# Adaptive-norm modulation at the start of the index projection: part of the shift-chunk sums moved from the Vector engine to TensorE products

A Trainium2 kernel in raw Bass, reviewed for correctness before it was run.

## The reference

~~~python
import math
import jax, jax.numpy as jnp
from jax import lax
import numpy as np
D_MODEL = 1024
BATCH = 1
SEQ = 2048
DEPTH = 1
CHUNK = 64
Q_BLOCK = 128
A_HEADS = 4
A_DH = D_MODEL // 16
B_HEADS = 8
B_DH = D_MODEL // 16
IDX_HEADS = 16
IDX_DH = 64
TOPK_MAX = 256
D_FF = 4 * D_MODEL
EPS = 1e-6
D_MIX = A_HEADS * 2 * A_DH + B_HEADS * B_DH
IN_SIZES = (A_HEADS * 2 * A_DH, A_HEADS * 2 * A_DH, A_HEADS * 2 * A_DH,
            B_HEADS * B_DH, B_DH, B_DH,
            IDX_HEADS * IDX_DH, IDX_DH, IDX_HEADS)
N_IN = sum(IN_SIZES)
kernel_name = "hybrid_diffattn_dsa_adaln_block"
def rmsnorm(x, g):
    xf = x.astype(jnp.float32)
    y = xf * lax.rsqrt(jnp.mean(xf * xf, axis=-1, keepdims=True) + EPS)
    return y.astype(x.dtype) * g
def alibi_slopes(n):
    return jnp.asarray(2.0 ** (-8.0 * np.arange(1, n + 1, dtype=np.float32) / n), dtype=jnp.float32)
def chunk_allowed(q_pos, k_pos):
    return k_pos[None, :] < (q_pos[:, None] // CHUNK + 1) * CHUNK
def split_columns(proj):
    offsets = []
    acc = 0
    for size in IN_SIZES[:-1]:
        acc += size
        offsets.append(acc)
    return jnp.split(proj, offsets, axis=-1)
def diff_attention_block(q1, q2, k1, k2, v, lam, lam_init, subln_g, q_pos, slopes):
    L = k1.shape[1]
    k_pos = jnp.arange(L, dtype=jnp.int32)
    dist = jnp.abs(q_pos[:, None] - k_pos[None, :]).astype(jnp.float32)
    bias = jnp.where(chunk_allowed(q_pos, k_pos)[None],
                     -slopes[:, None, None] * dist[None], -jnp.inf)
    scale = A_DH ** -0.5
    s1 = jnp.einsum('bqhd,bkhd->bhqk', q1, k1).astype(jnp.float32) * scale + bias
    s2 = jnp.einsum('bqhd,bkhd->bhqk', q2, k2).astype(jnp.float32) * scale + bias
    attn = jax.nn.softmax(s1, axis=-1) - lam.astype(jnp.float32) * jax.nn.softmax(s2, axis=-1)
    o = jnp.einsum('bhqk,bkhv->bqhv', attn.astype(v.dtype), v)
    o = rmsnorm(o, subln_g) * (1.0 - lam_init)
    return o.reshape(o.shape[0], o.shape[1], -1)
def dsa_block(q, k, v, q_idx, k_idx, w_idx, q_pos, slopes, topk):
    L = k.shape[1]
    k_pos = jnp.arange(L, dtype=jnp.int32)
    rel = jax.nn.relu(jnp.einsum('bqhd,bkd->bqhk', q_idx, k_idx))
    score = jnp.einsum('bqh,bqhk->bqk', w_idx, rel).astype(jnp.float32)
    score = jnp.where(chunk_allowed(q_pos, k_pos)[None], score, -jnp.inf)
    kk = min(topk, L)
    top_val, top_idx = lax.top_k(score, kk)
    valid = top_val > -jnp.inf
    k_sel = jax.vmap(lambda kb, ib: kb[ib])(k, top_idx)
    v_sel = jax.vmap(lambda vb, ib: vb[ib])(v, top_idx)
    logits = jnp.einsum('bqhd,bqkd->bhqk', q, k_sel).astype(jnp.float32) * (B_DH ** -0.5)
    dist = jnp.abs(q_pos[None, :, None] - top_idx).astype(jnp.float32)
    logits = logits - slopes[None, :, None, None] * dist[:, None]
    logits = jnp.where(valid[:, None], logits, -jnp.inf)
    p = jax.nn.softmax(logits, axis=-1)
    o = jnp.einsum('bhqk,bqkd->bqhd', p.astype(v_sel.dtype), v_sel)
    return o.reshape(o.shape[0], o.shape[1], -1)
def setup_inputs(seed: int = 0) -> dict:
    key = jax.random.key(seed)
    ks = jax.random.split(key, 16)
    nrm = jax.random.normal
    f32 = jnp.float32
    return {
        "x": nrm(ks[0], (BATCH, SEQ, D_MODEL), f32),
        "c": nrm(ks[1], (BATCH, D_MODEL), f32),
        "norm1_g": 1.0 + 0.02 * nrm(ks[2], (DEPTH, D_MODEL), f32),
        "norm2_g": 1.0 + 0.02 * nrm(ks[3], (DEPTH, D_MODEL), f32),
        "w_ada": nrm(ks[4], (DEPTH, D_MODEL, 6 * D_MODEL), f32) * D_MODEL ** -0.5,
        "b_ada": 0.02 * nrm(ks[5], (DEPTH, 6 * D_MODEL), f32),
        "w_in": nrm(ks[6], (DEPTH, D_MODEL, N_IN), f32) * D_MODEL ** -0.5,
        "lam_q1": 0.1 * nrm(ks[7], (DEPTH, A_DH), f32),
        "lam_k1": 0.1 * nrm(ks[8], (DEPTH, A_DH), f32),
        "lam_q2": 0.1 * nrm(ks[9], (DEPTH, A_DH), f32),
        "lam_k2": 0.1 * nrm(ks[10], (DEPTH, A_DH), f32),
        "subln_g": 1.0 + 0.02 * nrm(ks[11], (DEPTH, 2 * A_DH), f32),
        "w_out": nrm(ks[12], (DEPTH, D_MIX, D_MODEL), f32) * D_MIX ** -0.5,
        "w_ff1": nrm(ks[13], (DEPTH, D_MODEL, D_FF), f32) * D_MODEL ** -0.5,
        "w_ff2": nrm(ks[14], (DEPTH, D_FF, D_MODEL), f32) * D_FF ** -0.5,
        "final_g": 1.0 + 0.02 * nrm(ks[15], (D_MODEL,), f32),
    }
def reference(x, c, norm1_g, norm2_g, w_ada, b_ada, w_in, lam_q1, lam_k1, lam_q2, lam_k2,
              subln_g, w_out, w_ff1, w_ff2, final_g):
    B, S, _ = x.shape
    topk = min(TOPK_MAX, S // 4)
    slopes_a = alibi_slopes(A_HEADS)
    slopes_b = alibi_slopes(B_HEADS)
    pos = jnp.arange(S, dtype=jnp.int32)
    cond = jax.nn.silu(c)
    for l in range(DEPTH):
        lam_init = 0.8 - 0.6 * math.exp(-0.3 * l)
        mod = jnp.einsum('bd,de->be', cond, w_ada[l]) + b_ada[l]
        sh1, sc1, g1, sh2, sc2, g2 = [m[:, None, :] for m in jnp.split(mod, 6, axis=-1)]
        h = rmsnorm(x, norm1_g[l]) * (1.0 + sc1) + sh1
        proj = jnp.einsum('bsd,de->bse', h, w_in[l])
        aq, ak, av, bq, bk, bv, iq, ik, iw = split_columns(proj)
        aq = aq.reshape(B, S, A_HEADS, 2, A_DH)
        ak = ak.reshape(B, S, A_HEADS, 2, A_DH)
        av = av.reshape(B, S, A_HEADS, 2 * A_DH)
        bq = bq.reshape(B, S, B_HEADS, B_DH)
        iq = iq.reshape(B, S, IDX_HEADS, IDX_DH)
        iw = iw * (IDX_HEADS * IDX_DH) ** -0.5
        lam = (jnp.exp(jnp.sum(lam_q1[l] * lam_k1[l])) - jnp.exp(jnp.sum(lam_q2[l] * lam_k2[l]))
               + lam_init)
        blocks = []
        for i in range(S // Q_BLOCK):
            q0, q_end = i * Q_BLOCK, (i + 1) * Q_BLOCK
            q_pos = pos[q0:q_end]
            oa = diff_attention_block(aq[:, q0:q_end, :, 0], aq[:, q0:q_end, :, 1],
                                      ak[:, :q_end, :, 0], ak[:, :q_end, :, 1], av[:, :q_end],
                                      lam, lam_init, subln_g[l], q_pos, slopes_a)
            ob = dsa_block(bq[:, q0:q_end], bk[:, :q_end], bv[:, :q_end],
                           iq[:, q0:q_end], ik[:, :q_end], iw[:, q0:q_end],
                           q_pos, slopes_b, topk)
            blocks.append(jnp.concatenate([oa, ob], axis=-1))
        mix = jnp.concatenate(blocks, axis=1)
        x = x + g1 * jnp.einsum('bsm,md->bsd', mix, w_out[l])
        h2 = rmsnorm(x, norm2_g[l]) * (1.0 + sc2) + sh2
        ff = jnp.einsum('bsf,fd->bsd',
                        jnp.square(jax.nn.relu(jnp.einsum('bsd,df->bsf', h2, w_ff1[l]))), w_ff2[l])
        x = x + g2 * ff
    return rmsnorm(x, final_g)
_drawn_inputs = setup_inputs
def setup_inputs(seed=0):
    import zlib
    import numpy as np
    out = dict(_drawn_inputs(seed))
    spreads = {}
    factors = {'norm2_g': 10.555,
     'lam_q1': 37.576,
     'lam_k1': 59.432,
     'lam_q2': 33.307,
     'lam_k2': 53.107,
     'subln_g': 7.725,
     'final_g': 7.947}
    for name, (base, spread) in spreads.items():
        noise = np.random.default_rng([zlib.crc32(name.encode()), seed]).standard_normal(out[name].shape)
        drawn = base * np.exp(spread * noise) if base else spread * noise
        out[name] = __import__('jax').numpy.asarray(drawn.astype(out[name].dtype))
    for name, factor in factors.items():
        out[name] = (out[name] * factor).astype(out[name].dtype)
    return out
~~~

## The kernel before

This version passed the check below.

Parts that the change does not touch are left out, as marked.

~~~python
import math
from contextlib import ExitStack
import concourse.bass as bass
from concourse import mybir
F32 = mybir.dt.float32
F32R = mybir.dt.float32r
I32 = mybir.dt.int32
U8 = mybir.dt.uint8
I8 = mybir.dt.int8
ALU = mybir.AluOpType
ACT = mybir.ActivationFunctionType
AX = mybir.AxisListType
P = 128
SEQ = 2048
DM = 1024
KT = DM // P
FF = 4 * DM
NB = SEQ // P
GT = 512
NG = SEQ // GT
DH = 64
A_HEADS, B_HEADS, I_HEADS = 4, 8, 16
N_IN = 3280
CT = (N_IN + P - 1) // P
LAST_COLS = N_IN - (CT - 1) * P
R_AQ, R_AK, R_AV, R_BQ, R_BK, R_BV, R_IQ, R_IK, R_IW = 0, 512, 1024, 1536, 2048, 2112, 2176, 3200, 3264
TOPK = min(256, SEQ // 4)
EPS = 1e-6
LAM_INIT = 0.8 - 0.6 * math.exp(0.0)
BIG = 1e30
SLOPE_A = [2.0 ** (-8.0 * (h + 1) / A_HEADS) for h in range(A_HEADS)]
SLOPE_B = [2.0 ** (-8.0 * (h + 1) / B_HEADS) for h in range(B_HEADS)]
IW_SCALE = (I_HEADS * DH) ** -0.5
TOPK_ROUNDS = 24
SHIFT_EXP = -12.0 * math.log(2.0)
SCH = 1024
QU = 3
TR = 3
PT = 3
INDEX_SLACK = 0.0636
REST_FROM, REST_PACE, ROUNDS, INDEX_MASK = 132.07, 8.185, -26.461, 168.05
INDEX_PLACES = dict(index=-10.95, relu=-518.06, add=-25.25, chain0=-91.79, chain1=-87.39, keep=-319.67, split=239.2,
                    lo=191.27, mm=29.75, evac=-79.21, evac_lo=-185.88, store=-387.22, kept_mask=-566.03,
                    weights=-221.42, vload=-82.91, ahead=56.8, vturn=-270.56, vcopy=-9.75)
ATT_SLACK = 0.1614
SCORES_AHEAD = 0.22
PLACES = dict(score=0.03, read=-3.29, exp=66.07, combine=-2.58, turn=-0.11, turned=-79.89, pv=0.26, out=-108.45,
              back=-88.77, backed=66.65, bias=38.40, search=-35.69, fetch=-21.49, keep=31.52, store=-45.68,
              chosen=29.67)
SEARCHES, ROUND = {12: 218.07, 13: 629.63, 14: 200.49, 15: 228.54}, -2.25
MASK_AT, MASK_STEP = 6.84, -26.95
INDEX_TILES = [17, 18, 19, CT - 1, 20, 21, 22, 23, 24]
assert sorted(INDEX_TILES) == list(range(R_IQ // P, CT))
SPLIT = 12
def bc(ap, n=P):
    return ap.partition_broadcast(n)
class Scratch:
    def __init__(self, nc):
        def t(name, shape):
            return nc.dram_tensor("dram_" + name, shape, F32, kind="Internal").ap()
# ... lines 61 to 65 left out
        self.masks = nc.dram_tensor("dram_masks", [NB, P, SEQ], U8, kind="Internal").ap()
# ... lines 67 to 71 left out
KEY_TILES = [*range(R_AK // P, R_AK // P + 4), R_BK // P, CT - 1]
# ... lines 73 to 82 left out
class Keep:
    def __init__(self, nc, ctx):
        def sb(name, shape, dt=F32):
            return ctx.enter_context(nc.sbuf_tensor(name, shape, dt))
# ... lines 87 to 99 left out
class Early:
    def __init__(self, nc, over):
        def sb(name, shape, dt=F32):
            return over.enter_context(nc.sbuf_tensor("early_" + name, shape, dt))
# ... lines 104 to 107 left out
        self.second = sb("second", [P, SEQ])
        self.queries = sb("queries", [P, QU, 2, 2, 2, P], F32R)
        self.diagonal = sb("diagonal", [P, GT])
        self.low = sb("low", [P, GT])
        self.ka = sb("ka", [P, 2 * A_HEADS, SEQ], F32R)
        self.rank = sb("rank", [P, SEQ])
        self.rank_kept = None
        self.ranks_kept = 0
def index_projection(nc, keep, scr, x, w_in, ht_hi, ht_lo, xt_first, ada_first, lamt, w_early, rest, c, norm1_g, norm2_g, w_ada, b_ada,
                     lam_q1, lam_k1, lam_q2, lam_k2):
    EC = 6 * DM // GT
    FIRST_CHUNKS = (2, 3, 0, 1)
    CHUNKS = FIRST_CHUNKS + tuple(range(4, EC))
    KH = KT // 2
    B_SH1, B_SC1, B_G1, B_SH2, B_SC2, B_G2 = range(0, 6 * KT, KT)
    VEC, TURNED = 64, 256
    ada_view = w_ada[0].rearrange("(p k) e -> p k e", k=KT)
    w_view = w_in[0].rearrange("(k p) e -> p k e", p=P)
    x_view = x[0].rearrange("(g t p) d -> g p t d", p=P, t=GT // P)
    TG = GT // P
    EV = 2
    WS = 3
    PB = 3
    EARLY = 3
    ADA_FROM = EARLY * NG - 2
    NI = len(INDEX_TILES)
    def stored_by(n):
        return sum(16 * stores_of(INDEX_TILES[order[m][0]]) for m in range(n % EV, n, EV))
    order = [(i, g) for g in range(NG) for i in range(EARLY)]
    order += [(i, g) for i in range(EARLY, NI) for g in range(NG)]
    through = [1 + max(n for n, (i, _) in enumerate(order) if i == tile) for tile in range(NI)]
    with ExitStack() as ctx:
        def sb(name, shape, dt=F32):
            return ctx.enter_context(nc.sbuf_tensor(name, shape, dt))
        def sem(name):
            return ctx.enter_context(nc.semaphore(name))
        xt_second = sb("xt", [P, TG, DM])
        ada = sb("ada_w", [P, 2, KH, GT])
        acc = sb("ada_sums", [P, 2, GT])
        vec = sb("ada_vectors", [P, P])
        vcol = sb("ada_vector_cols", [P, P])
        mcol = sb("ada_cols", [P, KT])
        gcol = sb("gate_cols", [P, P])
        grow = sb("gate_rows", [2 * KT, P])
        ccol = sb("ccol", [P, KT])
        ecol = sb("ecol", [P, KT])
        cond = sb("cond", [P, KT])
        ones = sb("ones", [P, 2])
        lamj = sb("lamj", [P, DH])
# ... lines 157 to 166 left out
        tps = ctx.enter_context(nc.psum_tensor("tps", [P, 4, GT], F32))
        ps = ctx.enter_context(nc.psum_tensor("ps", [P, PB, GT], F32))
        cps = ctx.enter_context(nc.psum_tensor("col_psum", [P, GT], F32))
# ... lines 170 to 185 left out
        s_ehi = sem("s_evac_hi")
        s_elo = sem("s_evac_lo")
        s_st = [sem(f"s_stored{n}") for n in range(EV)]
        s_sc = sem("s_scales")
        s_c = sem("s_c_in")
        s_lin = sem("s_lam_in")
        s_vec = sem("s_vectors_in")
        s_exp = sem("s_c_exp")
        s_lam = sem("s_lam")
        s_id = sem("s_ident")
        s_ones = sem("s_ones")
        s_ada = [[sem(f"s_ada{at}_in{n}") for n in range(2)] for at in range(len(FIRST_CHUNKS))]
        s_rest = [sem(f"s_ada_rest_in{n}") for n in range(2)]
        s_acc = sem("s_ada_summed")
        s_col = sem("s_ada_cols")
        s_vt = sem("s_vectors_turned")
        s_v = sem("s_dve_step")
        s_cols = sem("s_norm1_cols")
        s_gc = sem("s_gate_cols")
        s_gt = sem("s_gates_turned")
        s_gr = sem("s_gate_rows")
        s_gate = sem("s_gate_out")
        s_rw = sem("s_rest_first_in")
        s_rwh = sem("s_rest_first_hi")
        def xt(g):
            return xt_second if g % 2 else xt_first
        def ada_in(at, h):
            if at in (1, 2, 3):
                return ada_first[:, at - 1, h * KH:(h + 1) * KH, :]
            return ada[:, h]
        def junk(g):
# ... lines 217 to 224 left out
        with nc.Block(no_gpsimd_drain=True) as block:
            @block.gpsimd
            def _(pool):
# ... lines 228 to 233 left out
                def load_ada(at):
                    for h in range(2):
                        pool.wait_ge(s_acc, KT * (at - 1) + KH * (h + 1))
                        e = CHUNKS[at]
                        pool.dma_start(ada[:, h], ada_view[:, h * KH:(h + 1) * KH, e * GT:(e + 1) * GT]).then_inc(s_rest[h], 16)
                nc.gpsimd.memset(keep.ident[:], 0.0).then_inc(s_id, 1)
                pool.wait_ge(s_id, 1)
# ... lines 241 to 265 left out
            def _(sp):
                sp.dma_start(ccol[:], c.rearrange("o (p k) -> p (o k)", k=KT)).then_inc(s_c, 16)
                for at, e in enumerate(FIRST_CHUNKS):
                    if at == 2:
                        sp.dma_start(xt(0)[:], x_view[0]).then_inc(s_x[0], 16)
                    for h in range(2):
                        sp.dma_start(ada_in(at, h), ada_view[:, h * KH:(h + 1) * KH, e * GT:(e + 1) * GT]
                                     ).then_inc(s_ada[at][h], 16)
                for i in (1, 2):
                    tile = INDEX_TILES[i]
# ... lines 276 to 287 left out
            def _(act):
# ... lines 289 to 296 left out
                def evac(n):
# ... lines 298 to 300 left out
                    if INDEX_TILES[order[n][0]] == CT - 1:
                        act.wait_ge(s_sc, 2)
                        e = nc.scalar.activation(ev_hi[:, n % EV, :], ps[:, n % PB, :], ACT.Copy, scale=scale[:])
                    else:
                        e = nc.scalar.activation(ev_hi[:, n % EV, :], ps[:, n % PB, :], ACT.Copy)
                    e.then_inc(s_ehi, 1)
                def squares(g, tiles):
                    act.wait_ge(s_x[g % 2], 16 * (g // 2 + 1))
                    if g == 1:
                        act.wait_ge(s_acc, 2 * KT)
                    for t in tiles:
                        if g or t:
# ... lines 313 to 350 left out
                for g in range(1, NG):
                    evac(EARLY * (g - 1))
                    first_parts(g, range(0, KH))
                    if g + 1 < NG:
                        squares(g + 1, range(0, 2))
                    evac(EARLY * g - 2)
                    first_parts(g, range(KH, KT))
                    if g + 1 < NG:
                        squares(g + 1, range(2, TG))
# ... lines 360 to 371 left out
            def _(dve):
# ... lines 373 to 376 left out
                def evac(n):
                    dve.wait_ge(s_ehi, n + 1)
                    by = scale[:] if INDEX_TILES[order[n][0]] == CT - 1 else 1.0
                    nc.vector.scalar_tensor_tensor(out=ev_lo[:, n % EV, :], in0=ps[:, n % PB, :], scalar=by,
                                                   in1=ev_hi[:, n % EV, :].bitcast(F32),
                                                   op0=ALU.mult, op1=ALU.subtract).then_inc(s_elo, 1)
                    if ada_after(n) is not None:
                        for h in range(2):
                            ada_sums(ada_after(n), h)
                step = [0]
                def then(ins):
                    step[0] += 1
                    ins.then_inc(s_v, 1)
                    dve.wait_ge(s_v, step[0])
                def ada_sums(at, h, between=None):
                    if at < 4:
                        dve.wait_ge(s_ada[at][h], 16)
                    else:
                        dve.wait_ge(s_rest[h], 16 * (at - 3))
                    if h == 0 and at >= 2:
                        dve.wait_ge(s_col, at - 1)
                    for k in range(h * KH, (h + 1) * KH):
                        if between and k == (h + 1) * KH - 2:
                            between()
                        if k == 0:
                            ins = nc.vector.tensor_scalar(acc[:, at % 2, :], ada_in(at, h)[:, k % KH, :], cond[:, k:k + 1], None,
                                                          ALU.mult)
                        else:
                            dve.wait_ge(s_acc, KT * at + k)
                            ins = nc.vector.scalar_tensor_tensor(out=acc[:, at % 2, :], in0=ada_in(at, h)[:, k % KH, :],
                                                                 scalar=cond[:, k:k + 1], in1=acc[:, at % 2, :],
                                                                 op0=ALU.mult, op1=ALU.add)
                        ins.then_inc(s_acc, 1)
                def sums_of(block, dst):
                    return nc.vector.tensor_tensor(dst, cps[:, block:block + KT], vcol[:, block:block + KT], ALU.add)
                def norm_cols(n, scale_block, shift_block, done):
                    dve.wait_ge(s_col, done)
                    then(sums_of(scale_block, mcol[:]))
                    nc.vector.scalar_tensor_tensor(out=keep.cols[:, 2 * n, :], in0=mcol[:], scalar=1.0,
                                                   in1=vcol[:, (6 + n) * KT:(7 + n) * KT], op0=ALU.add, op1=ALU.mult)
                    return sums_of(shift_block, keep.cols[:, 2 * n + 1, :])
                nc.vector.memset(ones[:], 1.0).then_inc(s_ones, 1)
                nc.vector.memset(vec[DH:P, :], 0.0).then_inc(s_ones, 1)
                nc.vector.memset(gcol[:], 0.0).then_inc(s_ones, 1)
                nc.vector.memset(scale[0:DH], 1.0).then_inc(s_sc, 1)
                nc.vector.memset(scale[DH:P], IW_SCALE).then_inc(s_sc, 1)
                dve.wait_ge(s_exp, 1)
                then(nc.vector.tensor_scalar(ecol[:], ecol[:], 1.0, None, ALU.add))
                then(nc.vector.reciprocal(ecol[:], ecol[:]))
                then(nc.vector.tensor_tensor(cond[:], ccol[:], ecol[:], ALU.mult))
                def lambdas():
                    dve.wait_ge(s_lin, 64)
# ... lines 429 to 448 left out
                def activations(g):
                    for k in range(KT + 1):
                        n = g * KT + k
                        if g == 0 and k == 1:
                            split_w(0)
                        if k == KH:
                            if g:
                                evac(EARLY * g - 2)
# ... lines 457 to 469 left out
                ada_sums(0, 0)
                dve.wait_ge(s_vt, 1)
                nc.vector.tensor_copy(vcol[:], cps[:, VEC:VEC + P])
                ada_sums(0, 1)
                lambdas()
                for h in range(2):
                    ada_sums(1, h)
                dve.wait_ge(s_exp, 2)
                nc.vector.scalar_tensor_tensor(out=keep.neg_lam[:], in0=lams[:, 3:4], scalar=-LAM_INIT,
                                               in1=lams[:, 2:3], op0=ALU.add, op1=ALU.subtract)
                ada_sums(2, 0)
                variance(0)
                ada_sums(2, 1, lambda: inverse(0))
                for h in range(2):
                    ada_sums(3, h)
                norm_cols(0, B_SC1, B_SH1, 4).then_inc(s_cols, 1)
                dve.wait_ge(s_cols, 1)
                activations(0)
                split_w(2)
                norms(1)
                for g in range(1, NG):
                    evac(EARLY * (g - 1))
                    activations(g)
                    if g + 1 < NG:
                        norms(g + 1)
                    evac(EARLY * g - 1)
                split_w(EARLY)
                dve.wait_ge(s_sc, 2)
                for n in range(EARLY * NG - EARLY, len(order)):
                    evac(n)
                    i, g = order[n]
                    if i >= EARLY and g == 0 and i + 1 < NI:
                        split_w(i + 1)
                    if n == len(order) - 3:
# ... lines 504 to 508 left out
                        dve.wait_ge(s_gt, 1)
                        nc.vector.tensor_copy(grow[:], cps[0:2 * KT, TURNED:TURNED + P]).then_inc(s_gr, 1)
            @block.tensor
            def _(pe):
                def unit(n, i, g):
                    if n >= PB:
                        pe.wait_ge(s_elo, n - PB + 1)
                    m = 0
                    for k in range(KT):
                        if i == 0:
                            pe.wait_ge(s_hl, KT * g + k + 1)
                        for a, b in ((w_hi, ht_hi), (w_hi, ht_lo), (w_lo, ht_hi)):
                            mm = nc.tensor.matmul(ps[:, n % PB, :], a[:, i % WS, k, :], b[:, g, k, :],
                                                  start=(m == 0), stop=(m == 3 * KT - 1))
                            m += 1
                    mm.then_inc(s_mm, 1)
                def turn(g, part, halves=(0, 1)):
                    pe.wait_ge(s_xn, TG * (g + 1))
                    first = part * KT // 2
                    for k in range(first + halves[0] * KT // 4, first + (halves[-1] + 1) * KT // 4):
                        n = g * KT + k
                        if n >= 4:
                            pe.wait_ge(s_uo if k % 2 else s_ue, (n - 4) // 2 + 1)
                        for t in range(TG):
                            tr = nc.tensor.transpose(tps[:, k % 4, t * P:(t + 1) * P],
                                                     xt(g)[:, t, k * P:(k + 1) * P], keep.ident[:])
                        tr.then_inc(s_tp, 1)
                def columns(at):
                    pe.wait_ge(s_acc, KT * (at + 1))
                    for j in range(GT // P):
                        col = CHUNKS[at] * (GT // P) + j
                        mm = nc.tensor.matmul(cps[:, col:col + 1], acc[:, at % 2, j * P:(j + 1) * P], ones[:, 0:1],
                                              start=True, stop=True)
                    mm.then_inc(s_col, 1)
                pe.wait_ge(s_id, 2)
                pe.wait_ge(s_vec, 48)
                pe.wait_ge(s_ones, 3)
                nc.tensor.matmul(cps[:, VEC:VEC + P], vec[:], keep.ident[:], start=True, stop=True).then_inc(s_vt, 1)
                for at in range(3):
                    columns(at)
                turn(0, 0, (0,))
                columns(3)
                turn(0, 0, (1,))
                turn(0, 1)
                for n, (i, g) in enumerate(order):
                    if ada_after(n - 3) is not None:
                        columns(ada_after(n - 3))
                    if n == len(order) - 1:
                        pe.wait_ge(s_gc, 1)
                        nc.tensor.matmul(cps[:, TURNED:TURNED + P], gcol[:], keep.ident[:], start=True,
                                         stop=True).then_inc(s_gt, 1)
                    if i < EARLY:
                        if g == 0:
                            pe.wait_ge(s_wlo, i + 1)
                        unit(n, i, g)
                        part = i - 1 if g == 0 else i
                        if g + 1 < NG and part in (0, 1):
# ... lines 566 to 570 left out
REST_TILES = list(range(INDEX_TILES[0]))
FULL_TILES = range(R_AV // P, R_AV // P + 4)
IQU = 3
EARLY_KEYS, EARLY_UNITS = 7, 3
FIRST_LOADS = 10.0
class Engines:
    SEEN = dict(PE=0.055, ACT=0.037, DVE=0.035, Q=0.1)
    WINDOW, RISES, FALLS = 3.413, 0.87, 0.42
# ... lines 579 to 586 left out
    def run(self, job, begin):
        cost = job.cost
        if job.engine == "PE":
# ... lines 590 to 598 left out
            self.before = job
            while begin >= self.window + self.WINDOW:
                self.close_window()
            if self.half:
                cost *= 2
            at, end = begin, begin + cost
            while end > self.window + self.WINDOW:
                self.used += self.window + self.WINDOW - max(at, self.window)
                self.close_window()
# ... lines 608 to 620 left out
def indexing_streams():
    streams = dict(index=[], relu=[], add=[], chain0=[], chain1=[], keep=[], split=[], lo=[], mm=[], evac=[], evac_lo=[],
                   store=[], kept_mask=[], weights=[], vload=[], ahead=[], vturn=[], vcopy=[])
    def put(stream, job):
# ... lines 625 to 629 left out
    for k, b in enumerate(range(2, NB)):
# ... lines 631 to 652 left out
        if b >= SPLIT:
            freed.append(put("keep", Step("keep", "Q", 0.55, 4.0, k + 1, [(add, 0.0)], block=b, k=k, n=n)))
            continue
        chain = f"chain{k % 2}"
        more = dict(block=b, k=k)
# ... lines 658 to 679 left out
    for i, tile in enumerate(REST_TILES):
        weights = []
        if i:
            after = [(loaded, 0.0)] + ([(units[4 * (i - 1) - 1], 0.0)] if i >= 2 else [])
            split = put("split", Step("split", "ACT", 0.946, 0.12, REST_FROM + REST_PACE * (i - 1.5), after, tile=tile, n=i))
            lows.append(put("lo", Step("lo", "DVE", 1.135, 0.09, REST_FROM + REST_PACE * (i - 1.5), [(split, 0.0)],
                                       tile=tile, n=i)))
# ... lines 687 to 759 left out
def indexing(nc, keep, scr, w_in, ht_hi, ht_lo, rest, before, early):
# ... lines 761 to 770 left out
    with ExitStack() as ctx:
        def sb(name, shape, dt=F32):
            return ctx.enter_context(nc.sbuf_tensor(name, shape, dt))
        def sem(name):
            return ctx.enter_context(nc.semaphore(name))
# ... lines 776 to 796 left out
        sps = ctx.enter_context(nc.psum_tensor("isps", [P, 2, SCH], F32))
        ps = ctx.enter_context(nc.psum_tensor("r_ps", [P, 4, GT], F32))
# ... lines 799 to 826 left out
        TK_NT, TK_N, TK_G, TK_R, TK_LO, TK_HI, TK_NEED, TK_T = range(8)
# ... lines 828 to 830 left out
        with nc.Block(no_gpsimd_drain=True) as block:
# ... lines 832 to 850 left out
            def _(pool):
# ... lines 852 to 904 left out
                for job in plan:
# ... lines 906 to 921 left out
                    elif job.kind == "keep":
                        pool.wait_ge(s_acc, job.n)
                        length = P * (job.block + 1)
                        pool.dma_start(scr.ranks[job.block - SPLIT, :, 0:length],
# ... lines 926 to 1017 left out
            def _(act):
# ... lines 1019 to 1022 left out
                for job in plan:
                    if job.kind == "relu":
                        act.wait_ge(s_qk, job.n + 1)
                        if job.n >= 2:
                            act.wait_ge(s_acc, job.n - 1)
                        nc.scalar.activation(spare[:, job.n % 2, 0:job.width], sps[:, job.n % 2, 0:job.width],
                                             ACT.Relu).then_inc(s_relu, 1)
# ... lines 1030 to 1037 left out
                    elif job.kind == "vcopy":
# ... lines 1039 to 1041 left out
                        else:
                            to = early.vb[:, 8 * (job.n - NB):8 * (job.n - NB) + 8, :].rearrange("p n d -> p (n d)")
                        nc.scalar.activation(to, ps[:, job.n % 4, :], ACT.Copy).then_inc(s_vout, 1)
                    elif job.kind == "split":
                        act.wait_ge(s_w, 16 * job.n)
# ... lines 1047 to 1062 left out
            def _(dve):
                step = [0]
                def mark(ins):
                    step[0] += 1
                    ins.then_inc(s_v, 1)
                    return step[0]
                def then(ins):
                    dve.wait_ge(s_v, mark(ins))
                before.wait(dve)
                nc.vector.memset(scale[:], 1.0).then_inc(s_sc, 1)
# ... lines 1073 to 1095 left out
                for job in plan:
# ... lines 1097 to 1101 left out
                    if job.kind == "add":
# ... lines 1103 to 1108 left out
                        if job.head == 0:
                            if job.block - 3 >= SPLIT:
                                dve.wait_ge(s_kept[job.k % 3], 16 * ((job.block - 3 - SPLIT) // 3 + 1))
                            nc.vector.tensor_scalar(dst, got, w, None, ALU.mult).then_inc(s_acc, 1)
                        else:
                            dve.wait_ge(s_acc, job.n - job.chunks + 1)
                            nc.vector.scalar_tensor_tensor(out=dst, in0=got, scalar=w, in1=dst,
                                                           op0=ALU.mult, op1=ALU.add).then_inc(s_acc, 1)
                    elif job.kind == "start":
                        dve.wait_ge(s_acc, job.n)
                        searched[q] = mark(nc.vector.tensor_reduce(col(TK_R), row, AX.X, ALU.max, apply_absolute_value=True))
                    elif job.kind == "steps":
                        dve.wait_ge(s_v, searched[q])
                        then(nc.vector.tensor_scalar(col(TK_R).bitcast(I32), col(TK_R).bitcast(I32), 0x7F800000, None,
                                                     ALU.bitwise_and))
# ... lines 1124 to 1143 left out
                    elif job.kind == "mask":
# ... lines 1145 to 1154 left out
                        elif job.part == 1:
                            dve.wait_ge(s_v, searched[q])
                            if job.k:
                                dve.wait_ge(s_mask, job.k)
# ... lines 1159 to 1161 left out
                        elif job.part == 2:
                            dve.wait_ge(s_v, searched[q])
                            searched[q] = mark(nc.vector.tensor_tensor_scan(out=row, data0=tied, data1=tied, initial=0.0,
                                                                            op0=ALU.add, op1=ALU.max))
                        elif job.part == 3:
                            dve.wait_ge(s_v, searched[q])
                            searched[q] = mark(nc.vector.scalar_tensor_tensor(out=tied, in0=row, scalar=col(TK_NEED), in1=tied,
                                                                              op0=ALU.is_le, op1=ALU.mult))
                        else:
                            dve.wait_ge(s_v, searched[q])
                            nc.vector.tensor_tensor(under, under, tied, ALU.subtract).then_inc(s_mask, 1)
                    elif job.kind == "lo":
# ... lines 1174 to 1183 left out
SETS = FF // 2 // P
WOPS = 8
RING = 4
def output_mlp(nc, keep, scr, late, block, done, x, subln_g, w_out, w_ff1, w_ff2, final_g, out):
    FIRST, LAST = -2, NB + 1
    LOOP, LOOP_END = 4, NB - 8
    HALF = SEQ // 2
    HF = FF // 2
    D2 = DM // 2
    KH = KT // 2
    NS = 2 * SETS
    PER = NS // 2
    PAIRS = HF // (2 * P)
    STAGES = (P_A11, P_S1, P_S2, P_A12, P_S3, P_S4, P_A22)
    NT = HALF // P
    B_X, B_Z, B_Y, B_W = range(4)
# ... lines 1200 to 1215 left out
    LOWS = ((P_A11, P_S2, P_S1, P_S3, P_A12, P_S4, P_A22), (P_S1, P_A11, P_S2, P_S3, P_A12, P_S4, P_A22))
    SUMS = {P_S1: 1, P_S3: 2, P_S2: 3, P_S4: 4}
    ON_ACT = (0, 1, PER - 2, PER - 1, PER, PER + 1)
    w1_view = w_ff1[0].rearrange("(k p) f -> p k f", p=P)
    with ExitStack() as ctx:
        def sb(name, shape, dt=F32):
            return ctx.enter_context(nc.sbuf_tensor(name, shape, dt))
        def sem(name):
            return late.enter_context(nc.semaphore(name))
        with ExitStack() as one:
            def sb1(name, shape, dt=F32):
                return one.enter_context(nc.sbuf_tensor(name, shape, dt))
# ... lines 1228 to 1235 left out
        with ExitStack() as two:
            def sb2(name, shape, dt=F32):
                return two.enter_context(nc.sbuf_tensor(name, shape, dt))
# ... lines 1239 to 1251 left out
        with ExitStack() as zero:
            def sb0(name, shape, dt=F32):
                return zero.enter_context(nc.sbuf_tensor(name, shape, dt))
# ... lines 1255 to 1273 left out
        with ExitStack() as copied:
            copied.enter_context(nc.sbuf_tensor("before_s4", [P, 4 * DM + DM + 4 * DM + 8 * DM + 20 * DM], F32))
            s2_copy = copied.enter_context(nc.sbuf_tensor("s2_copy", [P, 4, KH, P], F32))
        with ExitStack() as banks:
            ps = banks.enter_context(nc.psum_tensor("m_ps", [P, 8, GT], F32))
        mps = ctx.enter_context(nc.psum_tensor("mps", [P, DM], F32))
        ops = ctx.enter_context(nc.psum_tensor("ops", [P, 2, DM], F32))
        hps = ctx.enter_context(nc.psum_tensor("hps", [P, DM], F32))
# ... lines 1282 to 1562 left out
        def _(act):
# ... lines 1564 to 1610 left out
            def first_copy(n):
# ... lines 1612 to 1614 left out
                if n:
                    act.wait_ge(c_c, 5 * (n - 1) + 4)
                nc.scalar.activation(tmp[:, 0], ps[:, 3 * (n % 2)], ACT.Copy).then_inc(c_p1, 1)
            def relu(n):
                act.wait_ge(c_p, ran[n, 2])
# ... lines 1620 to 1623 left out
                if n:
                    act.wait_ge(c_a, 8 * n)
                    act.wait_ge(q_a[P_A11], 16 * n)
                nc.scalar.activation(act_in[:, P_A11], ps[:, 3 * (n % 2)], ACT.Relu).then_inc(c_re, 1)
                if n in ON_ACT:
                    act.wait_ge(c_re, n + 1)
# ... lines 1630 to 1750 left out
            for ii in range(7):
# ... lines 1752 to 1756 left out
                for t in range(NT):
                    if ii == 0:
                        act.wait_ge(c_bk, t + 1)
                        if t == 0:
                            for op in range(7):
                                act.wait_ge(q_a[op], 16 * NS)
                            act.wait_ge(c_a, 8 * NS)
                        nc.scalar.activation(total[:, B_X, t, :], ps[:, t], ACT.Copy).then_inc(c_x, 1)
                    if t == 2:
                        prep(c0 + PAIRS)
# ... lines 1767 to 1776 left out
        def _(dve):
# ... lines 1778 to 1893 left out
            def w1_sums12(n):
# ... lines 1895 to 1898 left out
                if n:
                    dve.wait_ge(c_wl, made[n - 1, 3])
                nc.vector.tensor_tensor(tt[:, 0], raw[:, 0:KH, 1], raw[:, 0:KH, 0], ALU.subtract).then_inc(c_wt, 1)
                dve.wait_ge(c_wt, 4 * n + 1)
                nc.vector.tensor_tensor(tt[:, 1], raw[:, KH:KT, 1], tt[:, 0], ALU.subtract).then_inc(c_wt, 1)
            def w1_sum3(n):
                if n >= NS:
                    return
                raw = wr[:, n % 2]
                nc.vector.tensor_tensor(raw[:, 0:KH, 1], raw[:, KH:KT, 1], raw[:, 0:KH, 1], ALU.subtract).then_inc(c_wt, 1)
            def w1_sum4(n):
                raw = wr[:, n % 2]
                dve.wait_ge(c_wt, 4 * n + 2)
                dve.wait_ge(c_wl, made[n, 0])
                nc.vector.tensor_tensor(raw[:, 0:KH, 0], raw[:, KH:KT, 0], tt[:, 1], ALU.subtract).then_inc(c_wt, 1)
            def w1_low(n, j):
                if n >= NS:
# ... lines 1916 to 2205 left out
        def _(pe):
            def turn_mix(t, other):
# ... lines 2208 to 2213 left out
                tr.then_inc(s_mt, 1)
            def products(t, slot, half, between=None):
                n = 0
                for k in range(KT):
# ... lines 2218 to 2340 left out
MIX_BEFORE = (1, 1, 4, 2, 2, 2)
MASK_PARTS = 5
# ... lines 2343 to 2581 left out
def attention(nc, keep, scr, late, block, early, spent):
# ... lines 2583 to 2585 left out
    with ExitStack() as ctx:
        def sb(name, shape, dt=F32):
            return ctx.enter_context(nc.sbuf_tensor(name, shape, dt))
        def sem(name):
            return late.enter_context(nc.semaphore(name))
# ... lines 2591 to 2612 left out
        sps = ctx.enter_context(nc.psum_tensor("sps", [P, 2, SCH], F32))
        tps = ctx.enter_context(nc.psum_tensor("tps2", [P, TR, GT], F32))
        ops = ctx.enter_context(nc.psum_tensor("ops2", [P, 2 * P], F32))
# ... lines 2616 to 2639 left out
        TK_NT, TK_N, TK_G, TK_R, TK_LO, TK_HI, TK_NEED, TK_T = range(8)
# ... lines 2641 to 2847 left out
        def _(dve):
            step = [0]
            def mark(ins):
                step[0] += 1
                ins.then_inc(s_v, 1)
                return step[0]
            def then(ins):
                dve.wait_ge(s_v, mark(ins))
            then(nc.vector.tensor_tensor(table[:, SEQ - P:SEQ], table[:, SEQ - P:SEQ], early.diagonal[:, P:2 * P],
                                         ALU.min))
# ... lines 2858 to 2869 left out
            for job in plan:
# ... lines 2871 to 2878 left out
                elif job.kind == "steps":
                    n = job.length
                    dve.wait_ge(s_v, searched)
                    then(nc.vector.tensor_scalar(col(TK_R).bitcast(I32), col(TK_R).bitcast(I32), 0x7F800000, None,
                                                 ALU.bitwise_and))
# ... lines 2884 to 2903 left out
                elif job.kind == "mask":
# ... lines 2905 to 2917 left out
                    elif job.part == 1:
                        dve.wait_ge(s_v, searched)
                        nc.vector.tensor_scalar(col(TK_NEED), col(TK_N), float(TOPK - n), None, ALU.add)
                        searched = mark(nc.vector.scalar_tensor_tensor(out=tied, in0=row, scalar=col(TK_LO), in1=under,
                                                                       op0=ALU.is_ge, op1=ALU.mult))
                    elif job.part == 2:
                        dve.wait_ge(s_v, searched)
                        searched = mark(nc.vector.tensor_tensor_scan(out=row, data0=tied, data1=tied, initial=0.0,
                                                                     op0=ALU.add, op1=ALU.max))
                    elif job.part == 3:
                        dve.wait_ge(s_v, searched)
                        searched = mark(nc.vector.scalar_tensor_tensor(out=tied, in0=row, scalar=col(TK_NEED), in1=tied,
                                                                       op0=ALU.is_le, op1=ALU.mult))
                    else:
                        dve.wait_ge(s_v, searched)
                        nc.vector.tensor_tensor(under, under, tied, ALU.subtract).then_inc(s_mask, 1)
                elif job.kind == "bias":
# ... lines 2935 to 3002 left out
def hybrid_block(nc, x, c, norm1_g, norm2_g, w_ada, b_ada, w_in, lam_q1, lam_k1, lam_q2, lam_k2,
                 subln_g, w_out, w_ff1, w_ff2, final_g, out):
    scr = Scratch(nc)
    with ExitStack() as ctx:
        keep = Keep(nc, ctx)
        first = nc.free_semaphores[0]
        with ExitStack() as over:
            over.enter_context(nc.sbuf_tensor("first_high_group", [P, KT, GT], F32))
            w_early = over.enter_context(nc.sbuf_tensor("w_early", [P, 2, KT, P], F32))
            over.enter_context(nc.sbuf_tensor("before_last_group", [P, 2 * KT * GT - 2 * KT * P - 4 * DH], F32))
            lamt = over.enter_context(nc.sbuf_tensor("lamt", [P, 4, DH], F32))
            xt_first = over.enter_context(nc.sbuf_tensor("xt_first", [P, GT // P, DM], F32))
            over.enter_context(nc.sbuf_tensor("first_low_group", [P, KT, GT], F32))
            ada_first = over.enter_context(nc.sbuf_tensor("ada_first", [P, 3, KT, GT], F32))
        with ExitStack() as over:
            early = Early(nc, over)
        with ExitStack() as inner:
            ht_hi = inner.enter_context(nc.sbuf_tensor("ht_hi", [P, NG, KT, GT], F32R))
            ht_lo = inner.enter_context(nc.sbuf_tensor("ht_lo", [P, NG, KT, GT], F32R))
            with ExitStack() as over:
                rest = Rest(over.enter_context(nc.sbuf_tensor("r_w_raw", [P, KT, P], F32)),
                            over.enter_context(nc.sbuf_tensor("r_w_hi", [P, 2, KT, P], F32R)),
                            over.enter_context(nc.sbuf_tensor("r_w_lo", [P, 2, KT, P], F32R)))
# ... lines 3026 to 3032 left out
_INS = ["x", "c", "norm1_g", "norm2_g", "w_ada", "b_ada", "w_in", "lam_q1", "lam_k1", "lam_q2", "lam_k2",
        "subln_g", "w_out", "w_ff1", "w_ff2", "final_g"]
def kernel(**inputs):
# ... lines 3036 to 3040 left out
    for name in _INS:
        a = np.ascontiguousarray(inputs[name])
        arrays[f"in_{name}"] = a
        args.append(nc.dram_tensor(f"in_{name}", a.shape, mybir.dt.from_np(a.dtype), kind="ExternalInput").ap())
    args.append(nc.dram_tensor("out_0", (1, SEQ, DM), F32, kind="ExternalOutput").ap())
# ... lines 3046 to 3049 left out
~~~

## The change

The Vector engine's weighted sums over `w_ada` gate the first normalised group. For the two shift chunks (`at` 2 and 3), the terms k = 3, 6 and 7 are therefore taken off it and computed on the idle TensorE. Each is a product of the raw weight slice with `cond[:, k:k+1]`, accumulated in eight unused columns of the last `ps` bank. The Vector engine adds these columns into the bias columns `vcol` before `norm_cols`, and its `s_acc` steps are widened so that every existing wait keeps its value. `columns(3)` also moves ahead of the first transposes.

~~~diff
--- before.py
+++ after.py
@@ -119,9 +119,10 @@
     FIRST_CHUNKS = (2, 3, 0, 1)
     CHUNKS = FIRST_CHUNKS + tuple(range(4, EC))
     KH = KT // 2
     B_SH1, B_SC1, B_G1, B_SH2, B_SC2, B_G2 = range(0, 6 * KT, KT)
-    VEC, TURNED = 64, 256
+    VEC, TURNED, PART = 64, 256, 384
+    BY_PRODUCTS = (3, 6, 7)
     ada_view = w_ada[0].rearrange("(p k) e -> p k e", k=KT)
     w_view = w_in[0].rearrange("(k p) e -> p k e", p=P)
     x_view = x[0].rearrange("(g t p) d -> g p t d", p=P, t=GT // P)
     TG = GT // P
@@ -197,8 +198,9 @@
         s_ada = [[sem(f"s_ada{at}_in{n}") for n in range(2)] for at in range(len(FIRST_CHUNKS))]
         s_rest = [sem(f"s_ada_rest_in{n}") for n in range(2)]
         s_acc = sem("s_ada_summed")
         s_col = sem("s_ada_cols")
+        s_part = sem("s_ada_part_cols")
         s_vt = sem("s_vectors_turned")
         s_v = sem("s_dve_step")
         s_cols = sem("s_norm1_cols")
         s_gc = sem("s_gate_cols")
@@ -394,10 +396,13 @@
                     else:
                         dve.wait_ge(s_rest[h], 16 * (at - 3))
                     if h == 0 and at >= 2:
                         dve.wait_ge(s_col, at - 1)
+                    split = 2 <= at < 4
                     for k in range(h * KH, (h + 1) * KH):
-                        if between and k == (h + 1) * KH - 2:
+                        if split and k in BY_PRODUCTS:
+                            continue
+                        if between and k == KH + 1:
                             between()
                         if k == 0:
                             ins = nc.vector.tensor_scalar(acc[:, at % 2, :], ada_in(at, h)[:, k % KH, :], cond[:, k:k + 1], None,
                                                           ALU.mult)
@@ -405,9 +410,12 @@
                             dve.wait_ge(s_acc, KT * at + k)
                             ins = nc.vector.scalar_tensor_tensor(out=acc[:, at % 2, :], in0=ada_in(at, h)[:, k % KH, :],
                                                                  scalar=cond[:, k:k + 1], in1=acc[:, at % 2, :],
                                                                  op0=ALU.mult, op1=ALU.add)
-                        ins.then_inc(s_acc, 1)
+                        after = k + 1
+                        while split and after in BY_PRODUCTS:
+                            after += 1
+                        ins.then_inc(s_acc, after - k)
                 def sums_of(block, dst):
                     return nc.vector.tensor_tensor(dst, cps[:, block:block + KT], vcol[:, block:block + KT], ALU.add)
                 def norm_cols(n, scale_block, shift_block, done):
                     dve.wait_ge(s_col, done)
@@ -481,8 +489,11 @@
                 variance(0)
                 ada_sums(2, 1, lambda: inverse(0))
                 for h in range(2):
                     ada_sums(3, h)
+                dve.wait_ge(s_part, 2)
+                then(nc.vector.tensor_tensor(vcol[:, B_SH1:B_SH1 + KT], ps[:, PB - 1, PART:PART + KT], vcol[:, B_SH1:B_SH1 + KT],
+                                             ALU.add))
                 norm_cols(0, B_SC1, B_SH1, 4).then_inc(s_cols, 1)
                 dve.wait_ge(s_cols, 1)
                 activations(0)
                 split_w(2)
@@ -539,16 +550,29 @@
                         col = CHUNKS[at] * (GT // P) + j
                         mm = nc.tensor.matmul(cps[:, col:col + 1], acc[:, at % 2, j * P:(j + 1) * P], ones[:, 0:1],
                                               start=True, stop=True)
                     mm.then_inc(s_col, 1)
+                def part_columns(at):
+                    pe.wait_ge(s_v, 3)
+                    for h in range(2):
+                        pe.wait_ge(s_ada[at][h], 16)
+                    for j in range(GT // P):
+                        col = PART + CHUNKS[at] * (GT // P) + j
+                        for k in BY_PRODUCTS:
+                            mm = nc.tensor.matmul(ps[:, PB - 1, col:col + 1], ada_in(at, k // KH)[:, k % KH, j * P:(j + 1) * P],
+                                                  cond[:, k:k + 1], start=k == BY_PRODUCTS[0], stop=k == BY_PRODUCTS[-1])
+                    mm.then_inc(s_part, 1)
                 pe.wait_ge(s_id, 2)
                 pe.wait_ge(s_vec, 48)
                 pe.wait_ge(s_ones, 3)
                 nc.tensor.matmul(cps[:, VEC:VEC + P], vec[:], keep.ident[:], start=True, stop=True).then_inc(s_vt, 1)
                 for at in range(3):
+                    if at == 2:
+                        part_columns(at)
                     columns(at)
+                part_columns(3)
+                columns(3)
                 turn(0, 0, (0,))
-                columns(3)
                 turn(0, 0, (1,))
                 turn(0, 1)
                 for n, (i, g) in enumerate(order):
                     if ada_after(n - 3) is not None:
~~~

## The check

The check is the build for the chip, then a run in the instruction-level simulator with its race detector on. The run must end, and the outputs must be finite and agree with the reference within bounds. The ways it can end:

A. it passes
B. a data race: two accesses to the same memory (SBUF, PSUM or DRAM) that nothing orders, a PSUM bank conflict among them
C. a semaphore race: a wait that different increments can meet, or an increment or clear that is not ordered with a wait and can change what the wait sees
D. deadlock or hang: instructions wait on each other for ever, whether the build finds the cycle, the simulator stops, or the run times out
E. NaN or inf turns up in an output or on the way
F. wrong values: finite, but they differ from the reference by more than the check allows
G. a read of memory that was never written or still holds another tile's data, or an access out of bounds
H. the build refuses the kernel: no space, an operand or instruction that the hardware rules do not allow, or a check of the builder such as low-precision accumulation
I. the chip stops the program with an error

## The review, before the run

**s_acc counts.** `ins.then_inc(s_acc, after - k)` with `BY_PRODUCTS = (3, 6, 7)` gives these steps for at=2, starting from 16:
- k=0 reaches 17 and k=1 reaches 18.
- k=2 adds 2 and reaches 20.
- k=4 waits for 16+4=20 and reaches 21.
- k=5 waits for 21, adds 3 and reaches 24.

at=3 runs from 24 to 32 in the same way. `columns` waits for 24 and 32, and both are met. Pool's `load_ada(4)` waits for 28 and 32. It writes `ada`, which at=2 and 3 never use because `ada_in` returns `ada_first` for them. Later chunks still step by 1. Only the Vector engine raises `s_acc`, in order.

**Step of 2 or 3 on a compute instruction.** Every visible compute instruction elsewhere increments by 1, and the Trainium skill's front page also lists compute semaphores as stepping by 1. A builder that enforced this would refuse the kernel. Nothing shown states such a check, and the increment is an ordinary argument. This place deserves the least trust.

**between.** The old trigger, k=6, is now skipped. The new one, `k == KH + 1`, is k=5, which is not skipped. Only the h=1 call passes `between`, so `inverse(0)` still runs once.

**cond.** PE reads it after `pe.wait_ge(s_v, 3)`. The first three `then` calls are the add, the reciprocal and the product that writes `cond`. `s_v` has one incrementer in the code shown. The extra `then` shifts later counts, but `then` waits on its own counter. A hard-coded later wait would have to sit in omitted lines.

**ada_first.** PE waits for both `s_ada[at][h]` at 16 before reading. The tensor lies over `ht_lo` groups 1 to 3, and at=2 and 3 occupy groups 2 and 3. Writes there come after the Vector engine's `dve.wait_ge(s_part, 2)` and `s_cols`, or after unit 0 on PE, which follows in program order. Group 1's squares wait only for `2 * KT`. That fits at=1, which is not split.

**PSUM bank `ps[:, 2]`.** The columns are 384 to 387 for chunk 0 and 388 to 391 for chunk 1, exactly `PART:PART + KT`. Each column has its own run, start at k=3 and stop at k=7, finished before the next start. Per the Trainium skill's PSUM page, a start clears written bits over the bank but not data, so finished columns survive. `columns` relies on the same property in `cps`.

The Vector engine reads the bank after `s_part` reaches 2. The next PE write there is unit 2. It follows unit 0's waits on `s_hl` and its own wait for `s_wlo` at 3, both downstream of that read. No bank conflict remains.

**vcol.** The in-place add is wrapped in `then`, so its result has landed before `norm_cols` reads `vcol[:, 0:8]`. `sums_of(B_SH1)` then gives partial sums plus bias plus products, each once. vcol was filled long before, with `s_acc` waits in between.

**Deadlock.** `columns(3)` now precedes `turn(0, 0, (0,))`. `ada_sums(3)` needs only `s_ada` and `s_col >= 2`. `inverse(0)` depends on the squares, not on the transposes. `part_columns` needs only DMA and `cond`. There is no cycle.

**Layout and algebra.** `ada_in(at, k // KH)[:, k % KH, ...]` picks k=3 from half 0 and k=6, 7 from half 1. `(p k)` matches `cond[p, k]`. The output is [128, 1], and every partition is written. All operands are F32, as in `columns`.

**Numerics.** Only the summation order of the first shift changes, at fp32 rounding. A few top-k boundary choices could flip, as they already could.

**Resources.** The change adds one semaphore and no SBUF or PSUM. The total semaphore count is not visible.

Chances: A 0.82, B 0.03, C 0.02, D 0.02, E 0.01, F 0.03, G 0.01, H 0.05, I 0.01.

Forecast: A

## The result

The version passed the check.

## An earlier try

An earlier version of this change failed with a data race:

~~~text
PsumBankConflict: PSUM bank conflict (core 0): DVE READ(col_psum) and the earlier PE WRITE(col_psum) both use PSUM bank 7, partitions 0-31, and nothing orders them: the earlier instruction is PE instruction #41 and engine DVE is only synchronized with PE instructions through #37. Two engines may not access one 2048-byte PSUM bank within the same 32-partition quadrant at the same time, reads included and whether or not their bytes overlap (here partitions 0-127 on PE and 0-127 on DVE): the bank is one single-ported RAM per partition and the hardware does not arbitrate. On trn2 the NEFF runs to completion and NRT reports TRAINIUM_NC_ERROR_TYPE_PSUM_COLLISION (NRT_EXEC_COMPLETED_WITH_ERR, code 1004), a colliding read can return corrupted data and a colliding Activation or DVE write is mostly dropped; measured for every pairing of a PE write, an Activation read or write and a DVE read or write in one block, clean across quadrants and across banks. Order the two with a semaphore wait, or put them on different banks. (neuron-cc's scheduler fences such pairs, in a pass concourse does not run; Tile serializes the accesses to each PSUM bank.)
[cut]
~~~

From that version to this one:

~~~diff
--- before.py
+++ after.py
@@ -485,19 +485,19 @@
                 dve.wait_ge(s_exp, 2)
                 nc.vector.scalar_tensor_tensor(out=keep.neg_lam[:], in0=lams[:, 3:4], scalar=-LAM_INIT,
                                                in1=lams[:, 2:3], op0=ALU.add, op1=ALU.subtract)
                 ada_sums(2, 0)
                 variance(0)
                 ada_sums(2, 1, lambda: inverse(0))
                 for h in range(2):
                     ada_sums(3, h)
                 dve.wait_ge(s_part, 2)
-                then(nc.vector.tensor_tensor(vcol[:, B_SH1:B_SH1 + KT], cps[:, PART:PART + KT], vcol[:, B_SH1:B_SH1 + KT],
+                then(nc.vector.tensor_tensor(vcol[:, B_SH1:B_SH1 + KT], ps[:, PB - 1, PART:PART + KT], vcol[:, B_SH1:B_SH1 + KT],
                                              ALU.add))
                 norm_cols(0, B_SC1, B_SH1, 4).then_inc(s_cols, 1)
                 dve.wait_ge(s_cols, 1)
                 activations(0)
                 split_w(2)
                 norms(1)
                 for g in range(1, NG):
                     evac(EARLY * (g - 1))
                     activations(g)
@@ -552,19 +552,19 @@
                                               start=True, stop=True)
                     mm.then_inc(s_col, 1)
                 def part_columns(at):
                     pe.wait_ge(s_v, 3)
                     for h in range(2):
                         pe.wait_ge(s_ada[at][h], 16)
                     for j in range(GT // P):
                         col = PART + CHUNKS[at] * (GT // P) + j
                         for k in BY_PRODUCTS:
-                            mm = nc.tensor.matmul(cps[:, col:col + 1], ada_in(at, k // KH)[:, k % KH, j * P:(j + 1) * P],
+                            mm = nc.tensor.matmul(ps[:, PB - 1, col:col + 1], ada_in(at, k // KH)[:, k % KH, j * P:(j + 1) * P],
                                                   cond[:, k:k + 1], start=k == BY_PRODUCTS[0], stop=k == BY_PRODUCTS[-1])
                     mm.then_inc(s_part, 1)
                 pe.wait_ge(s_id, 2)
                 pe.wait_ge(s_vec, 48)
                 pe.wait_ge(s_ones, 3)
                 nc.tensor.matmul(cps[:, VEC:VEC + P], vec[:], keep.ident[:], start=True, stop=True).then_inc(s_vt, 1)
                 for at in range(3):
                     if at == 2:
                         part_columns(at)
~~~

## Which parts matter

Each of these was run through the same check:

- the change without its part at lines 409 to 409 (from `ins.then_inc(s_acc, 1)`) of the kernel before: deadlocked ("DeadlockException: Deadlock detected! / simulate(): machine quiescent with 30 timeline(s) still parked — deadlock: /   core 0 I-1064: parked on DeviceAcquire { device: Engine { engine: PE, component: WAIT_STAGE }, role: OTHER, parts: DeviceParts { mask: 65535, mode: 0 } }")
- the change without its part at lines 543 to 550 (from `pe.wait_ge(s_id, 2)`) of the kernel before: deadlocked ("DeadlockException: Deadlock detected! / simulate(): machine quiescent with 38 timeline(s) still parked — deadlock: /   core 0 I-1078: parked on DeviceAcquire { device: Engine { engine: PE, component: WAIT_STAGE }, role: OTHER, parts: DeviceParts { mask: 65535, mode: 0 } }")

## Why

**The bank of the product sums.** This was the most dangerous place, and the earlier try settles it. That version kept the sums in `cps`, the tensor `col_psum`, in columns that overlapped neither `VEC` nor `TURNED`. It still failed, because the two engines shared a bank and nothing ordered their accesses.

Counting PE matmuls from 1:
- the vector turn is #1
- `columns(0)` and `columns(1)` end at #9
- `part_columns(2)` ends at #21
- `columns(2)` ends at #25
- `part_columns(3)` ends at #37
- `columns(3)` ends at #41

The tool says DVE was "only synchronized with PE instructions through #37". That is what `dve.wait_ge(s_part, 2)` gives. DVE then read `cps` while `columns(3)` could still be writing it, since the wait for `s_col` at 4 comes only later, in `norm_cols`.

Now both the products and the read use `ps[:, PB - 1, PART:PART + KT]`. Between `s_part` at 2 and DVE's read, PE may still run `columns(3)` and the two `turn(0, 0, ...)` calls, but those write `cps` and `tps`. The next PE write to bank 2 of `ps` is unit 2. It follows unit 0's waits on `s_hl` and its own wait for `s_wlo` at 3. The lines that raise these two are left out, but the race detector found nothing.

**The `s_acc` count.** Each instruction carries the steps of the terms skipped after it: `ins.then_inc(s_acc, after - k)`. For at=2 the values are 17, 18, 20, 21, 24; at=3 ends at 32.

The run without this part deadlocks, and the numbers show where. In code order, `ada_sums(2, 0)` comes first and would leave the count at 19 after k=2. `ada_sums(2, 1)` then reaches k=4, where DVE waits for 16 + 4 = 20. Only DVE raises `s_acc`, so DVE waits on itself. Later in the chain, PE's `columns(2)` waits for 24. The tool text names only a parked PE instruction; the semaphore follows from the arithmetic.

**The `s_part` pair.** Two calls each end in `mm.then_inc(s_part, 1)`, and DVE waits for 2. The run without the PE-side part has no calls to `part_columns`, so DVE stops at `dve.wait_ge(s_part, 2)`, ahead of `norm_cols` and `activations(0)`. PE comes to rest later, where it needs DVE's work. That run also puts `columns(3)` back behind the first turn. It therefore does not settle whether that move matters; moving it back alone was not run.

**Accumulation.** The loop runs `for k in BY_PRODUCTS` inside the column loop, so each column's run closes before the next start. A start clears the written bits of the whole bank and leaves data alone. With the loops exchanged, a later column's start would make an earlier column's next product overwrite instead of add. This was not run.

**Operands.** `pe.wait_ge(s_v, 3)` is met only after the third `then`, which writes `cond`. Both `s_ada[at][h]` waits cover the raw weights. At 2 and 3 these lie over `ht_lo` groups 2 and 3, which are written much later.

**The last add.** The new `then` makes DVE wait until `vcol` has landed, before `norm_cols` reads `vcol[:, 0:8]`. A plain instruction there would have no wait of its own; before that read, DVE would wait for `s_col` at 4, which PE raises, and on a later instruction of its own, through the `then` inside `norm_cols`. This was not run.

The evidence does not show whether the change saves time.

## On a chip

Compute increments of 2 and 3 on `s_acc` pass the build and the simulator, but the Trainium skill's front page lists compute semaphores as stepping by 1, and no chip run is shown. Rounding of the one-column fp32 products on a chip, and its effect on near ties in the top-k choice, rests on nothing shown.

## The review in hindsight

The forecast was right. Two steps decided it: the written-out `s_acc` values, which the run without `after - k` confirms from the other side, and the check of bank 2 of `ps`, ending in "No bank conflict remains."

The ranking is open to question. The review said that the step of 2 or 3 "deserves the least trust" and gave H 0.05 against B 0.03. The build accepted the step, and the fault that an earlier version really had was a bank conflict.

For conflicts, the bank paragraph traced the wait before the read and the next writer of `ps`. It did not say why the sums are not in `cps`: `columns(3)` is issued right after `part_columns(3)`, so it may still be writing `cps` when `s_part` reaches 2. The printed order `part_columns(3)`, `columns(3)`, set against the wait `s_part` at 2 followed by `norm_cols(..., 4)`, shows this without a run.

The ordering through `s_hl` and `s_wlo` was taken as downstream of the read. Their increments are in lines left out, so this was a fair inference, and the run bears it out.

## What to carry to other kernels

When a second engine's result is placed in spare columns of a PSUM tensor, check the whole bank and not the columns alone: list every access that other engines make to it, reads included, and among them every write the producer issues after the increment that the reader waits for. When terms are skipped in a counted chain, write out the semaphore value after each remaining instruction and compare it with every wait, the chain's own next wait included: here that one would hang first. When a new wait is added on one engine, find the calls on the other engine that raise the semaphore to that number.
